# A change to a kernel

A Trainium2 kernel in raw Bass. Each change is traced through the code before it is run; then its result is given, and at the end why.

## The inputs

From the reference program:

~~~python
D_MODEL = 1024
BATCH = 1
SEQ = 256
DEPTH = 2
N_A = DEPTH // 2
N_B = DEPTH - N_A
D_FF = 2816
LRU_WIDTH = D_MODEL
LRU_BLOCKS = 4
LRU_BW = LRU_WIDTH // LRU_BLOCKS
CONV_W = 4
LRU_C = 8.0
N_HEADS = 16
HEAD_DIM = 64
D_ATTN = N_HEADS * HEAD_DIM
Q_BLOCK = 128
EPS = 1e-6
GRID_W = 64
CTX_LEN = 256
FOUR_GROUPS = 4
FOUR_GC = D_MODEL // 8
FOUR_WIDTH = FOUR_GROUPS * FOUR_GC
NA_HEADS = 8
NA_HEAD_DIM = D_MODEL // 16
NA_WIDTH = NA_HEADS * NA_HEAD_DIM
NA_WIN_ROWS = 8
NA_WIN_COLS = 16
POOL_SIZES = (2, 4, 8, 16)
POOL_GC = D_MODEL // len(POOL_SIZES)
MLP_HIDDEN = 4 * D_MODEL
N_MOD = 6
RMS_EPS = 1e-6
N_EVEN = (DEPTH + 1) // 2
N_ODD = DEPTH // 2
_drawn_inputs = setup_inputs
def setup_inputs(seed=0):
    out = dict(first_inputs(seed))
    for name, value in second_inputs(seed + 1).items():
        if name != "x":
            out[name + "_2"] = value
    return out
def setup_inputs(seed=0):
    import zlib
    import numpy as np
    out = dict(_drawn_inputs(seed))
    spreads = {}
    factors = {'ffn1_norm': 8.0,
     'mix_norm': 4.568,
     'a_b_r': 8.0,
     'a_b_i': 8.0,
     'kv_norm': 5.112,
     'k_norm': 8.0,
     'q_norm': 8.0,
     'ffn2_norm': 8.0,
     'norm1_g_2': 7.466,
     'norm2_g_2': 14.7,
     'q_norm_g_2': 24.853,
     'k_norm_g_2': 8.0,
     'rpb_2': 64.0,
     'pool_scale_2': 28.168}
    for name, (base, spread) in spreads.items():
        noise = np.random.default_rng([zlib.crc32(name.encode()), seed]).standard_normal(out[name].shape)
        drawn = base * np.exp(spread * noise) if base else spread * noise
        out[name] = __import__('jax').numpy.asarray(drawn.astype(out[name].dtype))
    for name, factor in factors.items():
        out[name] = (out[name] * factor).astype(out[name].dtype)
    return out
~~~

## The kernel

This version passes the check below. Parts that the changes do not touch are left out, as marked.

~~~python
from contextlib import ExitStack
import numpy as np
from concourse import bass, mybir
F32 = mybir.dt.float32
F32R = mybir.dt.float32r
ALU = mybir.AluOpType
ACT = mybir.ActivationFunctionType
AX_X = mybir.AxisListType.X
P = 128
D = 1024
T = 256
NC = D // P
# ... lines 13 to 17 left out
HD = 64
EPS = 1e-6
NMOD = 6
BIG = -1e30
UNIT = 1024
RING = 8
# ... lines 24 to 26 left out
GROUPS = [(0, 0), (0, 1), (0, 4), (0, 5), (0, 2), (0, 3), (0, 6), (0, 7), (0, 8), (0, 9), (0, 10), (0, 11)]
GROUPS += [(1, _n) for _n in range(12)]
HOME = {"ffn0": range(0, 4), "ffn1": range(4, 8), "ffn2": range(8, 13), "ffn3": range(13, 18), "mlp0": range(18, 22),
        "mlp1": range(22, 24)}
CTX_GROUPS = [[0, 1], [4, 5]]
MODS_AT = {"ffn0": [0] * 6 + [1] * 16, "ffn1": [0] * 6 + [1] * 16, "ffn2": [0] * 4 + [1, 1, 2, 1, 2, 1] + [1] * 12,
# ... lines 33 to 46 left out
PHASES = [("ffn0", 0), ("rec", 8), ("gates", 12), ("wout", 8), ("ffn1", 0),
# ... lines 48 to 55 left out
assert UNITS % RING == 0
# ... lines 57 to 76 left out
assert WHOLE[0] % 2 == 0 and DVE_HI - RING not in MOD_UNIT
# ... lines 78 to 80 left out
SMALL = ["ffn1_0", "ffn1_1", "mix_0", "mix_1", "kv", "ffn2_0", "ffn2_1", "n1_0", "n1_1", "n2_0", "n2_1",
# ... lines 82 to 87 left out
NSMALL = COL["kg"] + 4
CC = {"ident": 0, "ones": 128, "tri": 256, "stick": 384, "colmask": 768}
NCONST = CC["colmask"] + HD
# ... lines 91 to 93 left out
TY = {n: NC * i for i, n in enumerate(["cond", "cond2", "negabs", "e", "den", "q", "q2", "poly", "sp4", "nsp4", "relu",
                                       "G1", "Gc", "G2", "H1", "H2", "Gp", "s", "na", "na_rest", "tok", "tok_scale", "s_third", "s_one", "brh", "bih", "kcol", "kh", "kh1", "kh2", "kh3",
                                       "ky", "ky1", "ky2", "ky3"])}
OPS = {n: i for i, n in enumerate("ffn0 mix0 y ffn1 kv ffn2 mix1 att ffn3 even mixed mlp0 pool mlp1".split())}
ACC = {n: i for i, n in enumerate("ffn0 rec gate wout ffn1 k v ffn2 q wo ffn3 k2 fq2 v2 woe mlp0 pool mlp1".split())}
RD = {n: i for i, n in enumerate("ffn0 rec gate wout ffn1 k v ffn2 wo ffn3 k2 fq2 v2 woe mlp0 pool mlp1".split())}
NORMS = "start ffn0 wout ffn1 ctx ffn2 wo ffn3 woe pool".split()
NRM = {n: i for i, n in enumerate(NORMS)}
NORM_BANK = {n: 0 for n in ("start", "wout", "ctx", "wo", "ffn3", "woe", "pool")}
PE_SUMS = ["ffn3"]
POOL_SUMS = {"ctx": 0}
DVE_SUMS = {n: i for i, n in enumerate(n for n in NORMS if n not in PE_SUMS and n not in POOL_SUMS)}
ROOTS = {n: i for i, n in enumerate(n for n in NORMS if n != "ffn2")}
TS = T + 2
FRONT = {n: i for i, n in enumerate(["wout", "ffn2", "woe", "pool"])}
KCOL = 300
POOL_REACH = [1, 2, 4, 8]
CTX_FROM = 10
ATT_PUMP = [AT["wo"] + 4, AT["wo"] + 6] + [AT["ffn3"] + _g for _g in range(6)]
ATT_LO = [AT["wo"] + _n for _n in (2, 2, 3, 5, 7, 9, 11, 13)]
SUM_HALVES = 3
PLAIN = 4
WIDE = 7
TOKENS = MLS - 2
UP_BANK = [4, 5, 7, 6] + [4 + 2 * (_j % 2) for _j in range(PLAIN, FFS)]
NA_PUMP = [AT["woe"] + _n for _n in (3, 3, 4, 5, 6, 7, 8, 9)]
GATE_UNITS = [AT["gates"] + _n for _n in (0, 1, 2, 4, 8, 9, 10, 11)]
R_UNITS = [AT["gates"] + _n for _n in (3, 6)]
I_UNITS = [AT["gates"] + _n for _n in (5, 7)]
FFN_AT = {f"ffn{_n}": _n for _n in range(4)}
TURN_ORDER = (0, 2, 1, 3)
TURN_AT = {"ffn0": 0, "ffn1": 1, "ffn2": 2, "ffn3": 3, "mlp0": 4, "mlp1": 5}
FF_TOKENS = FFS - 3
STEPS = {"ffn0": 0, "ffn1": FFS, "ffn2": 2 * FFS, "ffn3": 3 * FFS, "mlp0": 4 * FFS, "mlp1": 4 * FFS + MLS}
class Signals:
    def __init__(self, sem):
        self.params_in = sem("params_in")
# ... lines 131 to 136 stand in the diff
        self.poolmat_in = sem("poolmat_in")
# ... lines 138 to 143 stand in the diff
        self.operand_ready = sem("operand_ready")
        self.acc_ready = sem("acc_ready")
        self.acc_read = sem("acc_read")
        self.sq_ready = sem("sq_ready")
        self.pool_sum = sem("pool_sum")
        self.ctx_ssq = sem("ctx_ssq")
        self.ssq_ready = sem("ssq_ready")
        self.ms_psum = sem("ms_psum")
        self.ms_ready = sem("ms_ready")
        self.root_ready = sem("root_ready")
        self.up_ready = sem("up_ready")
        self.up_scaled = sem("up_scaled")
        self.up_copied = sem("up_copied")
        self.both_full = sem("both_full")
        self.both_hi = sem("both_hi")
        self.both_lo = sem("both_lo")
        self.tok_sums = sem("tok_sums")
        self.front_updated = sem("front_updated")
        self.zeros_set = sem("zeros_set")
        self.sums_copied = sem("sums_copied")
        self.up_added = sem("up_added")
        self.gated = sem("gated")
        self.relu_done = sem("relu_done")
        self.shift_hi = sem("shift_hi")
        self.shift_lo = sem("shift_lo")
        self.hid_f32 = sem("hid_f32")
        self.first_down = sem("first_down")
        self.hid_hi_ready = sem("hid_hi_ready")
        self.hid_ready = sem("hid_ready")
        self.cond_silu = sem("cond_silu")
# ... lines 174 to 180 left out
        self.lam_abs = sem("lam_abs")
        self.lam_exp = sem("lam_exp")
# ... lines 183 to 275 left out
def build(nc, stream, x_in, ctx_in, small, consts, late, poolmat, tab, out):
    with ExitStack() as es:
        def sb(name, cols, dt=F32):
            return es.enter_context(nc.sbuf_tensor(name, [P, cols], dt))
        raw = sb("raw", RING * UNIT)
        w_hi = sb("w_hi", RING * UNIT, F32R)
        w_lo = sb("w_lo", RING * UNIT, F32R)
        x_t = sb("x", NC * T)
# ... lines 284 to 288 left out
        prm = sb("prm", NSMALL)
        cst = sb("cst", NCONST)
# ... lines 291 to 297 left out
        x = x_t[:, :].rearrange("p (k t) -> p k t", k=NC)
# ... lines 299 to 306 left out
        tok_home = {"ffn0": buf[2][:, :].rearrange("p (k t) -> p k t", k=4), "ffn1": buf[2][:, :].rearrange("p (k t) -> p k t", k=4), "ffn2": buf[3][:, :].rearrange("p (k t) -> p k t", k=4), "ffn3": buf[2][:, :].rearrange("p (k t) -> p k t", k=4),
# ... lines 308 to 318 left out
        whole = [buf5[:, 0:UNIT], buf5[:, UNIT:2 * UNIT]]
# ... lines 320 to 330 left out
        sp_slots = [buf5[:, 0:n_att], buf5[:, n_att:2 * n_att], nrm[:, 0:n_att]]
        q_tok = [[buf[0][:, 1024:1536], buf[0][:, 1536:2048]], [buf5[:, 1536:2048], buf[3][:, 1536:2048]]]
        eps_ms = buf[4][:, 1536:1792]
        na_slots = [buf5[:, 0:512], buf5[:, 512:1024], nrm[:, 0:512], nrm[:, 512:1024]]
        sp_hi, sp_lo = hid_hi_t[:, 0:n_att], hid_lo_t[:, 0:n_att]
        sp_hif = hid_hi_t[:, 0:n_att].bitcast(F32)
        sum_mats = hid_hi_t[:, n_att:n_att + 2 * P]
        ones_r, tri_r = sum_mats[:, 0:P], sum_mats[:, P:2 * P]
        ident, ones, tri = (cst[:, CC[n]:CC[n] + P] for n in ("ident", "ones", "tri"))
        stick = cst[:, CC["stick"]:CC["stick"] + STICK]
        colmask = cst[:, CC["colmask"]:CC["colmask"] + HD]
        def ck(t, k=NC):
            return t[:, :].rearrange("p (k t) -> p k t", k=k)
        def col(name, k=0, n=1):
            return prm[:, COL[name] + k:COL[name] + k + n]
        def ty(name, k=0, n=1):
            return tiny[:, TY[name] + k:TY[name] + k + n]
        def part(l, n, k=None, c=0):
            if k is None:
                return mod[:, l, NC * n:NC * (n + 1), c]
            return mod[:, l, NC * n + k, c:c + 1]
        def u_lo(k, t0=0, t1=None):
            t1 = t0 + T if t1 is None else t1
            at = 0 if t0 < T else 2 * T
            return u_all[:, k, at + t0:at + t1]
        def half(b):
            return slice(b * 512, (b + 1) * 512)
        def bank2(b):
            return psum[:, b, :].rearrange("p (k t) -> p k t", k=2)
        def over2(row):
            return row.unsqueeze(1).broadcast_to([P, 2, T])
        def sem(name):
            return es.enter_context(nc.semaphore(name))
        S = Signals(sem)
        raw_landed = [sem(f"raw_landed{n}") for n in range(RING // 2)]
        tab_in = [sem(f"tab_in{n}") for n in range(2)]
        block = es.enter_context(nc.Block())
# ... lines 368 to 384 stand in the diff
                    load(slot, stream[i * (RING // 2) + slot])
            sp.wait_ge(S.out_done, 5 * 16)
        @block.gpsimd
        def _(pool):
            gp = nc.gpsimd
            def sum_squares(n):
                m = POOL_SUMS[NORMS[n]]
                for b in range(1, 4):
                    pool.wait_ge(S.sq_ready, 4 * n + b + 1)
                    if b > 1:
                        pool.wait_ge(S.pool_sum, 3 * m + b - 1)
                    a = buf[4][:, half(0)]
                    gp.tensor_tensor(a, a, buf[4][:, half(b)], ALU.add).then_inc(S.pool_sum, 1)
                pool.wait_ge(S.pool_sum, 3 * m + 3)
                gp.tensor_tensor(buf[4][:, 0:T], buf[4][:, 0:T], buf[4][:, T:2 * T], ALU.add).then_inc(S.ctx_ssq, 1)
            def group_sum(acc, done, count, dst, landed, landings):
                gp.partition_all_reduce(mod_row[:, :], acc, P, bass.bass_isa.ReduceOp.add).then_inc(done, 1)
                pool.wait_ge(done, count)
                pool.dma_start(dst, mod_row[0:1, :].rearrange("o (p m) -> o p m", m=4)).then_inc(landed, 16)
                pool.wait_ge(landed, 16 * landings)
            def softplus_lo(g):
                if g > SUM_HALVES:
                    pool.wait_ge(S.cum_ready, g)
                pool.wait_ge(S.sp_hi, g - SUM_HALVES + 1)
                gp.tensor_tensor(sp_lo, sp_slots[g % 3], sp_hif, ALU.subtract).then_inc(S.sp_lo, 1)
            def last_unit(g):
                return max(c for c, (group, _) in MOD_UNIT.items() if group == g)
            def sum_groups(name):
                for g in HOME[name]:
                    l, at = GROUPS[g][0], 4 * GROUPS[g][1]
                    pool.wait_ge(S.lo_ready, last_unit(g) + 1)
                    group_sum(mod_acc[MOD_ACC[g]], S.mod_summed, g + 1, mod[:, l, at:at + 4, 0], S.mod_in, g + 1)
                    for f in range(2):
                        if g == CTX_GROUPS[f][-1]:
                            for n in range(2):
                                at = 4 * GROUPS[CTX_GROUPS[f][n]][1]
                                group_sum(ctx_acc[n], S.ctx_summed, 2 * f + n + 1, mod[:, 0, at:at + 4, 1], S.ctx_mod_in, 2 * f + n + 1)
            pool.wait_ge(S.hi_ready, 4)
            pool.dma_start(cst[:, CC["tri"]:], consts[:, CC["tri"]:]).then_inc(S.mixer_consts_in, 16)
            for n, name in enumerate(NORMS):
                if name == "ffn0":
                    sum_groups("ffn0")
                    pool.wait_ge(S.conv_tap, 2 * (CONV - 1) * 4)
                    pool.dma_start(buf5[:, 0:2 * UNIT], stream[WHOLE[0] // 2]).then_inc(S.whole_in, 16)
                if name == "ctx":
                    pool.wait_ge(S.acc_ready, 4 * ACC["wout"] + 4)
                    pool.dma_start(buf[3][:, :], ctx_in).then_inc(S.ctx_in, 16)
                    sum_groups("ffn1")
                if name == "woe":
                    sum_groups("ffn2")
                    for g in range(SUM_HALVES, NC):
                        softplus_lo(g)
                    sum_groups("ffn3")
                    pool.wait_ge(S.acc_ready, 4 * ACC["ffn3"] + 4)
                    pool.dma_start(buf5[:, 0:NLATE], late).then_inc(S.late_in, 16)
                    pool.dma_start(buf[2][:, 0:TABW], tab[0]).then_inc(tab_in[0], 16)
                    pool.wait_ge(S.mixed_lo, 4)
                    pool.dma_start(buf[4][:, 0:TABW], tab[1]).then_inc(tab_in[1], 16)
                if name == "pool":
                    pool.wait_ge(S.na_max, 16)
                    pool.dma_start(buf[2][:, :], poolmat).then_inc(S.poolmat_in, 16)
                    sum_groups("mlp0")
                if name in POOL_SUMS:
                    sum_squares(n)
            sum_groups("mlp1")
        @block.scalar
        def _(act):
            sc = nc.scalar
            nxt = [0]
            def split_hi(c):
                if c in MOD_UNIT or c in WHOLE or c == DVE_HI:
                    return
# ... lines 457 to 462 stand in the diff
                if before:
                    act.wait_ge(S.unit_used, SPLIT[before[0]] + 1)
                u = slice(slot * UNIT, (slot + 1) * UNIT)
                sc.activation(w_hi[:, u], raw[:, u], ACT.Copy).then_inc(S.hi_ready, 1)
            def pump_to(last):
                while nxt[0] <= min(last, UNITS - 1):
                    split_hi(nxt[0])
                    nxt[0] += 1
            def pump_one(last):
                if nxt[0] <= min(last, UNITS - 1):
                    split_hi(nxt[0])
# ... lines 474 to 481 stand in the diff
                if k == 0 and name in FRONT:
                    act.wait_ge(S.front_updated, FRONT[name] + 1)
                else:
                    x_updated(name, k // 2)
            def square(n, src, b):
                if b == 0 and n:
                    act.wait_ge(S.ms_psum, n)
                sc.activation(buf[4][:, half(b)], src[:, half(b)], ACT.Square).then_inc(S.sq_ready, 1)
            def root(name):
                act.wait_ge(S.ms_ready, NRM[name] + 1)
                sc.activation(root_t[:, 0:T], ms[:, 0:T], ACT.Sqrt).then_inc(S.root_ready, 1)
            def gain_operand(gain, name, norm=True, early=0, t0=0):
                for b in range(4):
                    for k in (2 * b, 2 * b + 1):
                        column_updated(name, k)
                        sc.activation(u_hi[:, k, t0:t0 + T], x[:, k, :], ACT.Identity, scale=col(gain, k))\
                          .then_inc(S.operand_hi, 1)
                    if norm:
                        square(NRM[name], x_t, b)
                pump_to(early - 1)
                if norm and name in ROOTS:
                    root(name)
            def norm_only(name, early=0):
                for b in range(4):
                    x_updated(name, b)
                    square(NRM[name], x_t, b)
                pump_to(early - 1)
                root(name)
            def normed_operand(n, shift):
                for k in range(NC):
# ... lines 512 to 518 left out
            def swiglu(name):
# ... lines 520 to 533 left out
                for j in range(FFS - 2):
                    hidden(j, unit_at(name, "down", j) if j >= 2 else 0)
                    pump_to(c0 + RING + j if j < 2 else unit_at(name, "down", j))
# ... lines 537 to 553 left out
            def mlp_operand(name, gain, b):
                mlp_hi(name, gain, b)
                square(NRM[name], x_t, b)
            def sqrelu(name):
# ... lines 558 to 560 left out
                def pumped(j):
                    return min(unit_at(name, "up", j + 1) + 1 + RING + int(MODS_AT[name][j + 1] > 0), last - 1 - 2 * (j == MLS - 2)) if j + 1 < MLS else last - 1
# ... lines 563 to 579 left out
                    act.wait_ge(S.both_full, NC * m + k + 1)
                    sc.activation(m_both[:, k, 0:T], ck(buf[3])[:, k, :], ACT.Identity, bias=part(m, 3, k)).then_inc(S.both_hi, 1)
                relu(0)
                relu(1)
                hi(0)
                pump_to(c0 + RING - 1)
                relu(2)
                hi(1)
                pump_to(c0 + 9)
                hi(2)
                pump_to(pumped(2))
                for j in range(3, MLS):
                    (relu if j < WIDE else copy_sums)(j)
                    if j < MLS - 2:
                        pump_one(pumped(j))
                    hi(j)
                    if j == MLS - 2:
                        for i in range(4):
                            copy_tokens(name, i)
                    pump_to(pumped(j))
                    if j < 5:
                        for k in range(4 * j - 12, 4 * j - 8):
                            both_hi(k)
                    if name == "mlp0" and j == 8:
                        sc.activation(ps_hi, part(1, 0).unsqueeze(2).broadcast_to([P, NC, 2]), ACT.Copy)\
                          .then_inc(S.pool_shift_hi, 1)
            def first_hi(b):
                x_updated("start", b)
                for k in (2 * b, 2 * b + 1):
                    sc.activation(u_hi[:, k, 0:T], x[:, k, :], ACT.Identity, scale=col("ffn1_0", k))\
# ... lines 610 to 622 stand in the diff
            swiglu("ffn0")
            gain_operand("mix_0", "ffn0", early=AT["rec"] + AHEAD)
            pump_to(AT["gates"] + 6)
            xc = ck(buf[0])
            act.wait_ge(S.mod_summed, HOME["ffn0"][-1] + 1)
            act.wait_ge(S.ctx_summed, 2)
            for b in range(4):
                act.wait_ge(S.acc_read, 4 * RD["rec"] + b + 1)
                for k in (2 * b, 2 * b + 1):
                    sc.activation(xc[:, k, :], pad[:, k, 0:T], ACT.Identity, bias=col("cb", k), scale=col("cw0", k))\
                      .then_inc(S.conv_first, 1)
            r, ig, tn = ck(buf[2]), ck(buf[3]), ck(buf[4])
            def xc_hi(b):
                act.wait_ge(S.conv_tap, 2 * (CONV - 1) * (b + 1))
                sc.activation(u_hi[:, 2 * b:2 * b + 2, T:2 * T], xc[:, 2 * b:2 * b + 2, :], ACT.Copy)\
                  .then_inc(S.xc_hi, 1)
            def r_gate(n):
                if n == 0:
                    act.wait_ge(S.lam_ready, 4)
                act.wait_ge(S.r_ready, n + 1)
                for k in (2 * n, 2 * n + 1):
                    sc.activation(r[:, k, :], bank2(n)[:, k % 2, :], ACT.Tanh, bias=ty("brh", k), scale=0.5).then_inc(S.r_read, 1)
            def i_gate(n):
                act.wait_ge(S.i_ready, n + 1)
                for k in (2 * n, 2 * n + 1):
                    sc.activation(ig[:, k, :], bank2(n)[:, k % 2, :], ACT.Tanh, bias=ty("bih", k), scale=0.5).then_inc(S.i_read, 1)
            def r_tanh(n):
                if n == 0:
                    act.wait_ge(S.ms_psum, NRM["ffn0"] + 1)
                act.wait_ge(S.r_read, 2 * n + 2)
                for k in (2 * n, 2 * n + 1):
                    sc.activation(tn[:, k, :], r[:, k, :], ACT.Tanh, bias=ty("sp4", k), scale=ty("sp4", k)).then_inc(S.lru_tanh, 1)
            def decay(n):
                act.wait_ge(S.lru_tanh, 2 * n + 2)
                for k in (2 * n, 2 * n + 1):
                    sc.activation(r[:, k, :], r[:, k, :], ACT.Exp, bias=ty("nsp4", k), scale=ty("nsp4", k)).then_inc(S.lru_decay, 1)
# ... lines 659 to 740 left out
            def q_roots(h):
# ... lines 742 to 745 left out
                sc.activation(root, root, ACT.Exp, scale=0.5).then_inc(S.q_root, 1)
# ... lines 747 to 762 left out
            def decay_rest(g):
                d = sp_slots[g % 3]
                act.wait_ge(S.z_abs, g + 1)
                sc.activation(d, d, ACT.Exp, scale=-1.0).then_inc(S.e_ready, 1)
# ... lines 767 to 779 left out
            def weights(g):
                act.wait_ge(S.w_arg, g + 1)
                z = z_slots[g % 4]
                sc.activation(z, z, ACT.Exp).then_inc(S.w_ready, 1)
# ... lines 784 to 868 left out
            def na_exp(i):
                act.wait_ge(S.na_max, i + 1)
                e, a = na_slots[i % 4], 4 * (i % 4)
                sc.activation(e, e, ACT.Exp, bias=ty("na", a + 1), scale=-1.0, accum_out=ty("na", a + 2)).then_inc(S.na_e, 1)
# ... lines 873 to 910 left out
            for b in range(4):
# ... lines 912 to 914 left out
                sc.activation(buf[4][:, half(b)], x_t[:, half(b)], ACT.Square).then_inc(S.tok_sq, 1)
# ... lines 916 to 923 left out
            mlp_hi("pool", "H2", 0)
            for b in range(4):
                if b < 3:
                    mlp_hi("pool", "H2", b + 1)
                square(NRM["pool"], x_t, b)
            pump_to(AT["mlp1"] + AHEAD + 1)
            root("pool")
            sqrelu("mlp1")
            for b in range(3):
                act.wait_ge(S.acc_read, 4 * RD["mlp1"] + 2 * b + 2)
                act.dma_start(out[:, half(b)], x_t[:, half(b)]).then_inc(S.out_done, 16)
            for k in (NC - 2, NC - 1):
                act.wait_ge(S.acc_read, 4 * RD["mlp1"] + k + 1)
                act.dma_start(out[:, k * T:(k + 1) * T], x_t[:, k * T:(k + 1) * T]).then_inc(S.out_done, 16)
        def sum_of(name, n):
            if name == "mlp1" and n in (0, 7):
                return bank2(4 if n == 0 else 5)[:, 0, :]
            return bank2(n // 2)[:, n % 2, :]
        @block.vector
        def _(dve):
            ve = nc.vector
            nxt = [0]
            chain = [0]
            def link(ins):
                chain[0] += 1
                ins.then_inc(S.dve_chain, 1)
                dve.wait_ge(S.dve_chain, chain[0])
            def split_lo(c):
                if c in MOD_UNIT:
                    modulate(c, *MOD_UNIT[c])
                    return
                u = slice((c % RING) * UNIT, (c % RING + 1) * UNIT)
                if c in WHOLE:
                    dve.wait_ge(raw_landed[c % RING // 2], 16 * (c // RING + 1))
                    dve.wait_ge(S.lo_ready, c)
                    dve.sem_inc(S.lo_ready, 1)
                    return
                if c == DVE_HI:
                    dve.wait_ge(raw_landed[c % RING // 2], 16 * (c // RING + 1))
                    dve.wait_ge(S.unit_used, SPLIT[c - RING] + 1)
                    ve.tensor_copy(w_hi[:, u], raw[:, u]).then_inc(S.hi_by_dve, 1)
                    dve.wait_ge(S.hi_by_dve, 1)
                dve.wait_ge(S.hi_ready, SPLIT[c] - (c >= DVE_HI))
                ve.tensor_tensor(w_lo[:, u], raw[:, u], w_hi[:, u].bitcast(F32), ALU.subtract).then_inc(S.lo_ready, 1)
            macs = [0]
            def accumulate(acc, w, k, which):
                c = ty("cond", 2 * k + which)
                if k == 0:
                    return ve.tensor_scalar(acc, w, c, None, ALU.mult)
                return ve.scalar_tensor_tensor(acc, w, c, acc, ALU.mult, ALU.add)
            def mac_done(ins):
                macs[0] += 1
                ins.then_inc(S.mod_mac, 1)
            def modulate(c, g, q):
                dve.wait_ge(raw_landed[(c % RING) // 2], 16 * (c // RING + 1))
                if g == 0 and q == 0:
                    dve.wait_ge(S.cond_silu, 1)
                if q == 0 and MOD_FREE[g]:
                    dve.wait_ge(S.mod_summed, MOD_FREE[g])
                f = 0 if g in CTX_GROUPS[0] else 1
                ctx = g in CTX_GROUPS[f]
                if ctx and q == 0 and f == 1:
                    dve.wait_ge(S.ctx_summed, 2)
                n = CTX_GROUPS[f].index(g) if ctx else None
                acc = mod_acc[MOD_ACC[g]]
                w = [raw[:, (c % RING) * UNIT + kk * 512:(c % RING) * UNIT + (kk + 1) * 512] for kk in range(2)]
                if q:
                    dve.wait_ge(S.lo_ready, c - MOD_BACK[c] + 1)
                mac_done(accumulate(acc, w[0], 2 * q, 0))
                first = macs[0]
                if ctx:
                    mac_done(accumulate(ctx_acc[n], w[0], 2 * q, 1))
                dve.wait_ge(S.mod_mac, first)
                ins = accumulate(acc, w[1], 2 * q + 1, 0)
                if ctx:
                    mac_done(ins)
                    dve.wait_ge(S.mod_mac, first + 1)
                    ins = accumulate(ctx_acc[n], w[1], 2 * q + 1, 1)
                ins.then_inc(S.lo_ready, 1)
            def pump_to(last):
                while nxt[0] <= min(last, UNITS - 1):
                    split_lo(nxt[0])
                    nxt[0] += 1
            def pump_one(last):
                if nxt[0] <= min(last, UNITS - 1):
                    split_lo(nxt[0])
                    nxt[0] += 1
            def acc_ready(name, b):
# ... lines 1012 to 1031 left out
            def update_x(name, coef=None, banks=range(4)):
                for b in banks:
# ... lines 1034 to 1038 left out
                    if coef is None or isinstance(coef, float):
                        ins = ve.scalar_tensor_tensor(x_t[:, half(b)], psum[:, b, :], coef or 1.0, x_t[:, half(b)],
# ... lines 1041 to 1046 left out
            def gain_operand_lo(op, gain, first=0, end=NC):
                for k in range(first, end):
                    dve.wait_ge(S.operand_hi, NC * OPS[op] + k + 1)
                    ve.scalar_tensor_tensor(u_lo(k), x[:, k, :], col(gain, k), u_hif[:, k, 0:T],
                                            ALU.mult, ALU.subtract).then_inc(S.operand_ready, 1)
# ... lines 1052 to 1058 left out
            def update_and_operand(name, op, gain, coef, t0=0):
# ... lines 1060 to 1063 left out
                for b in range(5):
# ... lines 1065 to 1068 left out
                    elif b < 4:
                        acc_ready(name, b)
                        ve.scalar_tensor_tensor(x_t[:, half(b)], psum[:, b, :], coef, x_t[:, half(b)],
# ... lines 1072 to 1077 left out
            def update_first(name, op, gain, coef, t0=0):
                def update(b):
                    acc_ready(name, b)
                    ve.scalar_tensor_tensor(x_t[:, half(b)], psum[:, b, :], coef, x_t[:, half(b)], ALU.mult, ALU.add)\
# ... lines 1082 to 1117 left out
            def decay_rates():
                dve.wait_ge(S.lam_exp, 1)
# ... lines 1120 to 1131 left out
            def swiglu(name):
# ... lines 1133 to 1151 left out
                for j in range(FFS - 2):
                    hidden(j, unit_at(name, "down", j) - 1 if j >= 3 else 0)
                    pump_to(c0 + RING + j if j < 2 else unit_at(name, "down", j) - 1)
                    if name == "ffn2" and CTX_FROM <= j <= CTX_FROM + NC:
                        context_operand(j - CTX_FROM)
                    if name == "ffn0" and j == 4:
# ... lines 1158 to 1171 left out
            def add_bias(l, at, end, c=0):
                link(ve.tensor_tensor(mod[:, l, at:end, c], mod[:, l, at:end, c],
                                      prm[:, COL["bmod"] + 48 * l + at:COL["bmod"] + 48 * l + end], ALU.add))
# ... lines 1175 to 1178 left out
            def sqrelu(name):
# ... lines 1180 to 1183 left out
                def pumped(j):
                    return min(unit_at(name, "up", j + 1) + 1 + RING, last - 1 - 2 * (j == MLS - 2)) if j + 1 < MLS else last - 1
# ... lines 1186 to 1221 left out
                pump_to(c0 + RING - 1)
                squared(1)
                low(1)
                pump_to(c0 + RING)
                pump_to(c0 + 9)
                squared(2)
                pump_to(c0 + 2 + RING)
                low(2)
                pump_to(pumped(2))
                for j in range(3, MLS):
                    if j < WIDE:
                        scaled(j, t2, "s", 4 + 2 * (j % 2))
                    else:
                        added(j)
                    if 3 < j < MLS - 2:
                        pump_one(pumped(j))
                    squared(j)
                    if 3 < j < MLS - 2:
                        pump_one(pumped(j))
                    low(j)
                    if 3 < j < 6:
                        for k in range(4 * j - 16, 4 * j - 12):
                            both_lo(k)
                    if j < 5:
                        for k in range(4 * j - 12, 4 * j - 8):
                            both_full(k)
                    if m and j == MLS - 1:
                        modulation_in(HOME["mlp1"][-1])
                        add_bias(1, 40, 48)
                    pump_to(pumped(j))
                    if name == "mlp0" and j == 9:
# ... lines 1253 to 1258 stand in the diff
            link(ve.tensor_tensor(ty("negabs", n=NC), ty("relu", n=NC), ty("q", n=NC), ALU.add))
# ... lines 1260 to 1268 stand in the diff
            rms("start")
            swiglu("ffn0")
            update_first("ffn0", "mix0", "mix_0", 0.5)
            link(ve.memset(pad[:, :, 0:CONV - 1], 0.0))
            pump_to(AT["rec"] + AHEAD - 1)
            rms("ffn0")
            pump_to(AT["rec"] + 7 + 3)
            pump_to(AT["gates"] + 6)
            for b in range(4):
                acc_ready("rec", b)
                ve.tensor_tensor(pad[:, 2 * b:2 * b + 2, CONV - 1:], bank2(b), over2(rstd[:, :]), ALU.mult)\
                  .then_inc(S.acc_read, 1)
            xc = ck(buf[0])
            def xc_lo(b):
                dve.wait_ge(S.xc_hi, b + 1)
                ve.tensor_tensor(u_lo(slice(2 * b, 2 * b + 2), T), xc[:, 2 * b:2 * b + 2, :],
                                 u_hif[:, 2 * b:2 * b + 2, T:2 * T], ALU.subtract).then_inc(S.xc_lo, 1)
            for b in range(4):
                base = 2 * (CONV - 1) * b
                for tap in range(1, CONV):
                    for kk in range(2):
                        if tap == 1:
                            dve.wait_ge(S.conv_first, 2 * b + kk + 1)
                        else:
                            dve.wait_ge(S.conv_tap, base + 2 * (tap - 2) + kk + 1)
                        k = 2 * b + kk
                        ve.scalar_tensor_tensor(xc[:, k, :], pad[:, k, tap:tap + T], col(f"cw{tap}", k), xc[:, k, :],
                                                ALU.mult, ALU.add).then_inc(S.conv_tap, 1)
                if b:
# ... lines 1298 to 1324 left out
            def y_lo(b):
                dve.wait_ge(S.operand_hi, NC * OPS["y"] + 2 * b + 2)
                ve.tensor_tensor(u_lo(slice(2 * b, 2 * b + 2)), ck(buf[1])[:, 2 * b:2 * b + 2, :],
# ... lines 1328 to 1373 left out
            gain_operand_lo("ffn2", "ffn1_1")
# ... lines 1375 to 1478 left out
            ve.tensor_copy(sum_mats, cst[:, CC["ones"]:CC["ones"] + 2 * P]).then_inc(S.sum_mats, 1)
# ... lines 1480 to 1564 left out
            def na_scores(i):
# ... lines 1566 to 1571 left out
                at = (h % 4) * 6 * HD + (2 - 2 * qt) * HD
                t = tabs[h // 4][:, at:at + T]
                bias = bass.AP(t.tensor, t.offset, [t.ap[0], [TABW - at, 2], [1, T]])
# ... lines 1575 to 1606 left out
            for b in range(5):
# ... lines 1608 to 1611 left out
                elif b == 1:
# ... lines 1613 to 1680 left out
        def _(pe):
            te = nc.tensor
            def unit_ready(c, i=0):
                pe.wait_ge(S.lo_ready, RING * i + c + 1)
# ... lines 1685 to 1688 left out
            def norm_sum(name):
# ... lines 1690 to 1701 left out
                if n == 0:
                    pe.wait_ge(S.consts_in, 16)
# ... lines 1704 to 1707 left out
            def product(dst, c, at, hi, lo, first, last, begins=None):
                w = slice((c % RING) * UNIT + at, (c % RING) * UNIT + at + P)
# ... lines 1710 to 1723 left out
            def second_unit(c, dst):
                at = (c % RING) * UNIT
                pe.wait_ge(S.hi_ready, SPLIT[c])
                for k in range(NC):
                    w = slice(at + k * P, at + (k + 1) * P)
# ... lines 1729 to 1734 left out
                for k in range(NC):
                    ins = te.matmul(dst, w_lo[:, at + k * P:at + (k + 1) * P], u_hi[:, k, 0:T], start=False, stop=k == NC - 1,
# ... lines 1737 to 1783 left out
            def wide_hi(c, i, bank, both=u_both):
                at = (c % RING) * UNIT
                pe.wait_ge(S.hi_ready, (RING - 2) * i + SPLIT[c] - (c >= DVE_HI))
                for k in range(NC):
                    ins = te.matmul(bank2(bank), w_hi[:, at + k * P:at + (k + 1) * P], both[:, k, :], start=k == 0, stop=False,
# ... lines 1789 to 1792 left out
            def wide_lo(c, i, bank, at_half=1, hi=u_hi):
                at = (c % RING) * UNIT
                unit_ready(c, i)
                for k in range(NC):
                    ins = te.matmul(bank2(bank)[:, at_half, :], w_lo[:, at + k * P:at + (k + 1) * P], hi[:, k, 0:T], start=False,
# ... lines 1798 to 1813 left out
            def token_products(b, c, hi, lo, first, last, begins):
                w = slice((c % RING) * UNIT + (b % 2) * 512, (c % RING) * UNIT + (b % 2 + 1) * 512)
                t = slice((b // 2) * P, (b // 2 + 1) * P)
# ... lines 1817 to 1830 left out
            def swiglu(name, norm, free=lambda: None):
                c0, h0, a0 = AT[name], STEPS[name], FFN_AT[name] * (FFS - PLAIN)
                def down(j, slot, c, i=0, last=False):
                    pe.wait_ge(S.hid_ready, h0 + j + 1)
                    one_k(c, i, ff_hi[:, slot, :], ff_lo[:, slot, :], 0, False, last)
                def down_tokens(j, slot, c, i=0, first=False, last=False):
                    pe.wait_ge(S.hid_ready, h0 + j + 1)
                    unit_ready(c, i)
                    for b in TURN_ORDER:
                        ins = token_products(b, c, ff_hi[:, slot, :], ff_lo[:, slot, :], first, last, b == 0)
# ... lines 1841 to 1844 left out
                if name == "ffn0":
# ... lines 1846 to 1945 left out
            pe.wait_ge(S.x_front_in, 16)
            busy(4)
            swiglu("ffn0", "start")
            project("rec", "mix0", 0, lambda b: read("ffn0", b), hooks={2: lambda: norm_sum("ffn0")})
            pe.wait_ge(S.ms_ready, NRM["ffn0"] + 1)
# ... lines 1951 to 1996 left out
            def token_product(dst, c, at, k, tt, first, last, t0=0):
                w, t = slice((c % RING) * UNIT + at, (c % RING) * UNIT + at + 512), slice(t0 + tt * P, t0 + (tt + 1) * P)
# ... lines 1999 to 2080 left out
            def sums_after(g):
# ... lines 2082 to 2085 left out
                te.matmul(bank2(4), tri, s[:, :, 0:T], start=True, stop=False, skip_group_check=True)
# ... lines 2087 to 2089 left out
                te.matmul(psum[:, 5, 0:T].rearrange("p (h c) -> p h c", h=2), tri, s[:, :, T:STICK], start=True, stop=True,
# ... lines 2091 to 2106 left out
            def attend(g):
                pe.wait_ge(S.w_ready, g + 1)
                for part_, (v0, at, end) in enumerate(((0, 0, T), (D, T, STICK))):
                    for h in range(2):
                        p0, f = HD * h, (2 * g + h) * HD
                        w = z_slots[g % 4][:, h * STICK + at:h * STICK + end]
# ... lines 2113 to 2151 left out
            for tt in range(2):
                for k in range(NC):
                    at = ((AT["k2"] + k // 2) % RING) * UNIT + (k % 2) * 512
                    w, t, dst = slice(at, at + 512), slice(T + tt * P, T + (tt + 1) * P), psum[:, 4 + tt, :]
# ... lines 2156 to 2167 left out
            def turn_keys2():
                read("k2", 3)
                for m in range(4):
                    for j in range(4):
                        at = (j + 2) % 4 * P
                        ins = te.transpose(psum[:, 4 + m, at:at + P], buf[4][:, j * 512 + m * P:j * 512 + (m + 1) * P], ident)
                    ins.then_inc(S.k2_turned, 1)
            def turn_queries2():
                pe.wait_ge(S.q2_scaled, 2)
                pe.wait_ge(S.dft1_out, 4)
                for b in range(2):
                    for m in range(4):
                        chunk, tt = 2 * b + m // 2, m % 2
                        at = 1024 + tt * 512 + chunk * P
                        ins = te.transpose(psum[:, 4 + b, m * P:(m + 1) * P], buf[0][:, at:at + P], ident)
                    ins.then_inc(S.q2_turned, 1)
            dftc = buf5[:, 1024:1024 + 2 * P]
            def token_dft(g):
# ... lines 2186 to 2191 left out
                for qt in range(2):
                    at = qt * 512
                    ins = te.matmul(psum[:, 4 + g % 2, :], buf[4][:, at + g * P:at + (g + 1) * P],
                                    buf5[:, at:at + 512], start=qt == 0, stop=qt == 1)
# ... lines 2196 to 2330 left out
            def pool_block(dst, g, at, hi, lo, first):
                c = AT["pool"] + g // 2
                w = slice((c % RING) * UNIT + ((g % 2) * 4 + at * 2) * P, (c % RING) * UNIT + ((g % 2) * 4 + at * 2 + 2) * P)
                ins = te.matmul(dst, hi, w_hi[:, w], start=first, stop=False, skip_group_check=True)
                te.matmul(dst, lo, w_hi[:, w], start=False, stop=False, skip_group_check=True)
                return ins, te.matmul(dst, hi, w_lo[:, w], start=False, stop=at == 1, skip_group_check=True)
            def pool_channels(g, halves=(0, 1)):
                if g % 2 == 0:
                    unit_ready(AT["pool"] + g // 2)
                for kk in halves:
                    k = 2 * g + kk
                    operand("pool", k)
                    for qt in range(2):
                        t = slice(qt * P, (qt + 1) * P)
# ... lines 2345 to 2390 left out
def weight_stream(w):
    units = np.zeros((UNITS, P, UNIT), np.float32)
# ... lines 2393 to 2396 left out
    def blocks(m):
        return m.reshape(2, 2, 2, P, 2, P).transpose(0, 3, 1, 2, 4, 5).reshape(2, P, UNIT)
    def halves(m):
        return m.reshape(4, 2, P, 512).transpose(0, 2, 1, 3).reshape(4, P, UNIT)
    mods = w["w_mod_2"].reshape(2, 4, 2, P, 12, 4, P).transpose(0, 4, 1, 3, 2, 6, 5).reshape(-1, P, UNIT)
# ... lines 2402 to 2434 left out
    return units.reshape(UNITS // 2, 2, P, UNIT).transpose(0, 2, 1, 3).reshape(UNITS // 2, P, 2 * UNIT)
def by_feature(v):
    return v.reshape(NC, P).T
def small_params(w):
    prm = np.zeros((P, NSMALL), np.float32)
# ... lines 2440 to 2443 left out
    for n, v in enumerate(vectors):
        prm[:, NC * n:NC * (n + 1)] = by_feature(v)
    prm[:, COL["cond"]:COL["cond"] + 2 * NC:2] = by_feature(w["c_2"][0])
    prm[:, COL["cond"] + 1:COL["cond"] + 2 * NC:2] = by_feature(w["c_ctx_2"])
    prm[:, COL["bmod"]:COL["bmod"] + 96] = w["b_mod_2"].reshape(96, P).T
    for name, v in (("kg", w["k_norm"]), ("qg", w["q_norm"][0]), ("kg2", w["k_norm_g_2"][0]),
                    ("qg2", w["q_norm_g_2"][0])):
        prm[:HD, COL[name]] = v
        prm[HD:, COL[name]] = v
    return prm
def shape_constants():
    p = np.arange(P)
    cst = np.zeros((P, NCONST), np.float32)
    cst[:, CC["ident"]:CC["ident"] + P] = np.eye(P)
    cst[:, CC["ones"]:CC["ones"] + P] = 1.0
    cst[:, CC["tri"]:CC["tri"] + P] = p[:, None] >= p[None, :]
    diagonal = np.where(p[:, None] < p[None, :], 0.0, BIG)
    cst[:, CC["stick"]:CC["stick"] + P] = diagonal
    cst[:, CC["stick"] + T:CC["stick"] + STICK] = diagonal
# ... lines 2463 to 2465 left out
    cst[:, CC["colmask"]:CC["colmask"] + HD] = np.tile(np.where(window, 0.0, BIG), (2, 1))
# ... lines 2467 to 2480 left out
    return cst, late, pools
def bias_windows(rpb):
# ... lines 2483 to 2485 left out
    for c in range(64):
        at = 64 + 15 - c
        rows = wide[:, :, at:at + 64]
# ... lines 2489 to 2491 left out
def kernel(**inputs):
# ... lines 2493 to 2497 left out
    cst, late, poolmat = shape_constants()
    arrays = {"stream": weight_stream(w), "x_in": tokens(w["x"][0]), "ctx_in": tokens(w["ctx_2"][0]),
              "small": small_params(w), "consts": cst, "late": late, "poolmat": poolmat, "tab": bias_windows(w["rpb_2"][0])}
# ... lines 2501 to 2509 left out
~~~

## The check

Each version is built for the chip and then run in the instruction-level simulator with its race detector on. The run must end, and the outputs must be finite and agree with the reference within bounds. A version can fail by a data race, a semaphore race, a deadlock, NaN or inf, wrong values, a read of memory that it has not written, or a refusal by the build. The simulator fills memory that was never written with NaN and refuses most reads of bytes that still belong to an earlier tile.

## Change 1, to the kernel above

~~~diff
--- before.py
+++ after.py
@@ -131,6 +131,8 @@
         self.consts_in = sem("consts_in")
         self.mixer_consts_in = sem("mixer_consts_in")
         self.x_front_in = sem("x_front_in")
+        self.first_gain_in = sem("first_gain_in")
+        self.x_second_in = sem("x_second_in")
         self.x_rest_in = sem("x_rest_in")
         self.ctx_in = sem("ctx_in")
         self.late_in = sem("late_in")
@@ -138,6 +140,7 @@
         self.out_done = sem("out_done")
         self.hi_ready = sem("hi_ready")
         self.first_unit_in = sem("first_unit_in")
+        self.third_unit_in = sem("third_unit_in")
         self.lo_ready = sem("lo_ready")
         self.unit_used = sem("unit_used")
         self.operand_hi = sem("operand_hi")
@@ -368,17 +371,20 @@
         @block.sync
         def _(sp):
             sp.dma_start(raw[:, 0:UNIT], stream[0][:, 0:UNIT]).then_inc(S.first_unit_in, 16)
-            sp.dma_start(prm[:, :], small).then_inc(S.params_in, 16)
-            sp.dma_start(x_t[:, 0:1024], x_in[:, 0:1024]).then_inc(S.x_front_in, 16)
+            sp.dma_start(prm[:, 0:NC], small[:, 0:NC]).then_inc(S.first_gain_in, 16)
+            sp.dma_start(x_t[:, 0:512], x_in[:, 0:512]).then_inc(S.x_front_in, 16)
+            sp.dma_start(x_t[:, 512:1024], x_in[:, 512:1024]).then_inc(S.x_second_in, 16)
             sp.dma_start(x_t[:, 1024:2048], x_in[:, 1024:2048]).then_inc(S.x_rest_in, 16)
             sp.dma_start(raw[:, UNIT:2 * UNIT], stream[0][:, UNIT:2 * UNIT]).then_inc(raw_landed[0], 16)
+            sp.dma_start(raw[:, 2 * UNIT:3 * UNIT], stream[1][:, 0:UNIT]).then_inc(S.third_unit_in, 16)
+            sp.dma_start(raw[:, 3 * UNIT:4 * UNIT], stream[1][:, UNIT:2 * UNIT]).then_inc(raw_landed[1], 16)
+            sp.dma_start(prm[:, NC:], small[:, NC:]).then_inc(S.params_in, 16)
+            sp.dma_start(cst[:, 0:CC["tri"]], consts[:, 0:CC["tri"]]).then_inc(S.consts_in, 16)
             def load(pair, src, i=0):
                 slot = pair % (RING // 2)
                 sp.dma_start(raw[:, 2 * slot * UNIT:2 * (slot + 1) * UNIT], src).then_inc(raw_landed[slot], 16)
-            for pair in range(1, RING // 2):
+            for pair in range(2, RING // 2):
                 load(pair, stream[pair])
-                if pair == 1:
-                    sp.dma_start(cst[:, 0:CC["tri"]], consts[:, 0:CC["tri"]]).then_inc(S.consts_in, 16)
             with sp.Fori(1, UNITS // RING) as i:
                 for slot in range(RING // 2):
                     sp.wait_ge(S.lo_ready, RING * i + 2 * slot + 2 - RING)
@@ -457,6 +463,8 @@
                 slot = c % RING
                 if c == 0:
                     act.wait_ge(S.first_unit_in, 16)
+                elif c == 2:
+                    act.wait_ge(S.third_unit_in, 16)
                 else:
                     act.wait_ge(raw_landed[slot // 2], 16 * (c // RING + 1))
                 before = [n for n in range(c - RING, -1, -RING) if n not in MOD_UNIT and n not in WHOLE]
@@ -474,8 +482,8 @@
                     nxt[0] += 1
             def x_updated(name, b):
                 if name == "start":
-                    act.wait_ge(S.x_front_in if b < 2 else S.x_rest_in, 16)
-                    act.wait_ge(S.params_in, 16)
+                    act.wait_ge(S.x_rest_in if b > 1 else S.x_second_in if b else S.x_front_in, 16)
+                    act.wait_ge(S.first_gain_in, 16)
                 else:
                     act.wait_ge(S.acc_read, 4 * RD[name] + b + 1)
             def column_updated(name, k):
@@ -610,13 +618,13 @@
                       .then_inc(S.operand_hi, 1)
             sc.preload_act_table_set("exp_and_others")
             pump_to(0)
-            act.wait_ge(S.lam_abs, 1)
-            sc.activation(ty("e", n=NC), ty("negabs", n=NC), ACT.Exp).then_inc(S.lam_exp, 1)
             for b in range(4):
                 first_hi(b)
             pump_to(3)
             for b in range(4):
                 square(0, x_t, b)
+            act.wait_ge(S.lam_abs, 1)
+            sc.activation(ty("e", n=NC), ty("negabs", n=NC), ACT.Exp).then_inc(S.lam_exp, 1)
             pump_to(7)
             root("start")
             sc.activation(ty("cond", n=16), col("cond", n=16), ACT.Silu).then_inc(S.cond_silu, 1)
@@ -1253,6 +1261,9 @@
                         dve.wait_ge(S.pool_shift_hi, 1)
                         ve.tensor_tensor(ps_lo, part(1, 0).unsqueeze(2).broadcast_to([P, NC, 2]), ps_hif, ALU.subtract).then_inc(S.pool_shift_lo, 1)
             ve.memset(zeros.bitcast(F32), 0.0).then_inc(S.zeros_set, 1)
+            pump_to(0)
+            gain_operand_lo("ffn0", "ffn1_0")
+            pump_to(3)
             dve.wait_ge(S.params_in, 16)
             link(ve.tensor_scalar(ty("relu", n=NC), col("lam", n=NC), -1.0, 0.0, ALU.mult, ALU.max))
             link(ve.tensor_scalar(ty("q", n=NC), col("lam", n=NC), 0.0, None, ALU.max))
@@ -1260,9 +1271,6 @@
             ve.tensor_scalar(ty("negabs", n=NC), ty("negabs", n=NC), -1.0, None, ALU.mult).then_inc(S.lam_abs, 1)
             ve.tensor_scalar(ty("brh", n=NC), col("br", n=NC), 0.5, None, ALU.mult).then_inc(S.lam_ready, 1)
             ve.tensor_scalar(ty("bih", n=NC), col("bi", n=NC), 0.5, None, ALU.mult).then_inc(S.lam_ready, 1)
-            pump_to(0)
-            gain_operand_lo("ffn0", "ffn1_0")
-            pump_to(3)
             for b in range(4):
                 add_squares("start", b)
             pump_to(7)
~~~

### Trace

Step 1. The hunks in order.
- Signals: adds `first_gain_in` and `x_second_in`.
- Signals: adds `third_unit_in`.
- `block.sync`: `prm` is loaded in two pieces (0:NC and NC:). The front of `x_t` is loaded in two pieces (0:512 and 512:1024). Ring pair 1 is loaded as unit 2 (`third_unit_in`) and unit 3 (`raw_landed[1]`). The `cst` load leaves the loop, which now starts at pair 2.
- `split_hi`: c == 2 waits `third_unit_in`.
- `x_updated("start", b)`: chooses among three x semaphores and waits `first_gain_in` in place of `params_in`.
- ACT prologue: the wait on `lam_abs` and the Exp into `ty("e")` move behind `first_hi`, `pump_to(3)` and the squares.
- DVE prologue: `pump_to(0)`, `gain_operand_lo("ffn0", "ffn1_0")` and `pump_to(3)` move ahead of `wait_ge(S.params_in, 16)` and the lam work.

Step 2. Semaphore count. The printed and omitted lines between 129 and 275 leave room for at most about 146 `sem(...)` lines. `raw_landed` gives 4, `tab_in` 2 and the change 3, so about 155 in all. The Trainium skill's overview gives 256 per NeuronCore. What the builder reserves for itself is not printed, but the margin is about 100.

Step 3. Do the split loads cover the same bytes? `stream` is returned as (UNITS//2, P, 2*UNIT), so `stream[1][:, 0:UNIT]` is unit 2 and goes to raw columns 2048:3072. `stream[1][:, UNIT:2*UNIT]` is unit 3 and goes to 3072:4096. The loop then loads pairs 2 and 3 into 4096:8192, so no slot is missed or written twice. `prm` 0:8 and 8:NSMALL are disjoint and complete. `x_t` 0:512, 512:1024 and 1024:2048 make up 8*256 = 2048 columns. Sizes match on both sides of each copy, the partition dimension is 128, and the last dimension is contiguous. The 32-byte rows of the gain load are below the size for line rate, which costs time only.

Step 4. Ring waits, first trips. `split_hi(0)` waits `first_unit_in`. c = 1 waits `raw_landed[0] >= 16`, which only the unit-1 DMA has raised. c = 2 waits `third_unit_in >= 16`, and c = 3 waits `raw_landed[1] >= 16`, raised only by the unit-3 DMA. No two DMAs in flight share a semaphore here, which is the hazard the DMA page describes.

Does DVE read unit 2 without its own wait? `split_lo(2)` waits `hi_ready` at `SPLIT[2]`; ACT issued that increment on the activation that read raw slot 2 after `third_unit_in`. The read is ordered through ACT.

Could unit 2 be a modulation unit, for which `modulate` would wait `raw_landed[1]`, no longer a signal of its landing? The MOD_UNIT table is left out. However, Pool starts with `wait_ge(S.hi_ready, 4)` and `MODS_AT["ffn0"]` opens with six zeros, so nothing printed suggests modulation among the first four units.

Step 5. Ring waits, later trips. For i = 1, slot = 1, SP waits `lo_ready >= 8 + 2 + 2 - 8 = 4`. That puts the lo passes of units 0 to 3 behind it, and with them ACT's reads and both first landings. Only then does pair 5 raise `raw_landed[1]` from 16 to 32. Unit 10 waits 16 * (10 // 8 + 1) = 32, and so does unit 11. At i = 2 the total is 48, matching units 18 and 19. The semaphore still gains 16 per ring trip, through to the last one.

Step 6. x on ACT. `first_hi(b)` reads x columns 2b and 2b+1, which are `x_t[:, 512*b:512*(b+1)]`. b = 0 waits `x_front_in` for 0:512, b = 1 waits `x_second_in` for 512:1024, and b = 2 and 3 wait `x_rest_in`. The square of each half follows all these waits on the same queue. The conditional `x_rest_in if b > 1 else x_second_in if b else x_front_in` yields exactly this.

Step 7. Is `col("ffn1_0", k)` inside `prm[:, 0:NC]`? `SMALL` lists "ffn1_0" first, and `small_params` fills `prm[:, NC * n:NC * (n + 1)]` for n = 0 first. So k = 0..7 fall in columns 0..7, which `first_gain_in` guards.

Step 8. Who reads `prm[:, NC:]` on ACT now that ACT does not wait on `params_in`? The first such read is `col("cond", n=16)` in the Silu. Ahead of it on ACT stands `act.wait_ge(S.lam_abs, 1)`. DVE raises `lam_abs` on an instruction after its own `wait_ge(S.params_in, 16)`, so the DMA precedes the Silu through DVE. The later `mix_0`, `cb` and `cw0` reads follow on the same ACT queue.

Step 9. DVE's moved block. `gain_operand_lo` waits `operand_hi >= k + 1` for k = 0..7 (`OPS["ffn0"]` = 0). ACT raises that count after waiting x and the gain, so DVE's reads of `x`, `col` and `u_hif` are ordered through ACT. The `link` counter is advanced in emission order; the moved block contains no `link`, so its values are unchanged. The lam lines still follow `params_in`, and the per-partition gain operand is the same form as before.

Step 10. Does the new order cross waits? ACT does unit 0 hi, eight operands, units 1 to 3 hi and four squares, all needing only DMAs for ring trip 0. `square(0, ...)` skips its `ms_psum` wait because n is 0. ACT then waits `lam_abs`. DVE does lo 0, eight lows, lo 1 to 3, then lam, and needs only ACT steps ahead of ACT's wait. `add_squares` follows lam and finds the squares already issued. SP issues all prologue loads without waits. The Exp precedes `swiglu("ffn0")`, where the `lam_exp` consumer is reached at the earliest. No cycle forms.

Step 11. The PE line `pe.wait_ge(S.x_front_in, 16)` followed by `busy(4)`. This signal formerly covered `x_t` 0:1024 and now covers 0:512. Does `busy` read beyond 512? Its body is left out. The TensorE page limits a moving operand to 512 columns, so a warm-up starting at column 0 would stay inside the first piece, but the printed lines cannot confirm this. It remains open.

Step 12. The `cst` load keeps `consts_in` at 16, and the PE waits it before the first norm sum. Pool's load from CC["tri"] on is disjoint. `x_rest_in` still signals the same bytes.

Step 13. Weighing. Every printed access stays ordered, counts keep their totals, and no cycle appears. The riskiest new accesses are the parameter reads on ACT, closed by `act.wait_ge(S.lam_abs, 1)` ahead of the Silu. The one unclosed place is the operand of `busy(4)` behind the narrowed `x_front_in`; if it reached past column 512, a data race would come first. The forecast is a pass.

Verdict before the run: it passes the check (chance of passing: 87 in 100).

### Result

The version passed the check.

## Why change 1 passed

A near version failed with a semaphore race:

~~~text
SemaphoreRace: Activation (I-311) waits for semaphore $249 raw_landed1 >= 16, which can be met by SP (I-58) (incremented it to 16) and also by SP (I-59) (incremented it to 32): on hardware the wait may pass after either.
~~~

From that version to this one (the hunks that bear on the fault; 2 others are left out):

~~~diff
--- before.py
+++ after.py
@@ -141,4 +141,5 @@
         self.hi_ready = sem("hi_ready")
         self.first_unit_in = sem("first_unit_in")
+        self.third_unit_in = sem("third_unit_in")
         self.lo_ready = sem("lo_ready")
         self.unit_used = sem("unit_used")
@@ -364,6 +365,4 @@
         def sem(name):
             return es.enter_context(nc.semaphore(name))
-        def landings(c):
-            return 16 * (c // RING + 1 + int(c % RING // 2 == 1 and c != 2))
         S = Signals(sem)
         raw_landed = [sem(f"raw_landed{n}") for n in range(RING // 2)]
@@ -377,7 +376,7 @@
             sp.dma_start(x_t[:, 512:1024], x_in[:, 512:1024]).then_inc(S.x_second_in, 16)
             sp.dma_start(x_t[:, 1024:2048], x_in[:, 1024:2048]).then_inc(S.x_rest_in, 16)
-            for n in range(1, 4):
-                at = slice(n % 2 * UNIT, (n % 2 + 1) * UNIT)
-                sp.dma_start(raw[:, n * UNIT:(n + 1) * UNIT], stream[n // 2][:, at]).then_inc(raw_landed[n // 2], 16)
+            sp.dma_start(raw[:, UNIT:2 * UNIT], stream[0][:, UNIT:2 * UNIT]).then_inc(raw_landed[0], 16)
+            sp.dma_start(raw[:, 2 * UNIT:3 * UNIT], stream[1][:, 0:UNIT]).then_inc(S.third_unit_in, 16)
+            sp.dma_start(raw[:, 3 * UNIT:4 * UNIT], stream[1][:, UNIT:2 * UNIT]).then_inc(raw_landed[1], 16)
             sp.dma_start(prm[:, NC:], small[:, NC:]).then_inc(S.params_in, 16)
             sp.dma_start(cst[:, 0:CC["tri"]], consts[:, 0:CC["tri"]]).then_inc(S.consts_in, 16)
@@ -465,6 +464,8 @@
                 if c == 0:
                     act.wait_ge(S.first_unit_in, 16)
+                elif c == 2:
+                    act.wait_ge(S.third_unit_in, 16)
                 else:
-                    act.wait_ge(raw_landed[slot // 2], landings(c))
+                    act.wait_ge(raw_landed[slot // 2], 16 * (c // RING + 1))
                 before = [n for n in range(c - RING, -1, -RING) if n not in MOD_UNIT and n not in WHOLE]
                 if before:
~~~

The weakest place is the landing of ring pair 1, now split into two DMAs that SP issues back to back with no wait between them. If both raised one semaphore, a count of 16 would not say which unit had landed.

The near version did that. Its loop raised `raw_landed[n // 2]` for n = 2 and n = 3. Its `landings(2)` gives 16 * (0 + 1 + 0) = 16, and `landings(3)` gives 32. The message names that shape: Activation I-311 waits for `raw_landed1 >= 16`, which SP I-58 or I-59 can meet. These are the unit-2 and unit-3 loads, the first two DMAs to raise it.

The rule comes from the message, and the DMA skill page agrees: engine completions of a later DMA can fill the count of an earlier one.

Here unit 2 raises only `S.third_unit_in`, and `elif c == 2:` waits for it. Unit 3 alone lifts `raw_landed[1]` to 16. The next load of that slot waits for `lo_ready >= 4` before lifting it to 32, so the formula `16 * (c // RING + 1)` still fits units 10 and 11.

The delayed parameters are kept safe separately: `act.wait_ge(S.lam_abs, 1)` precedes the Silu's read, and DVE raises that signal after its `params_in` wait.

On a chip. No chip run of this version is shown, and a pass in the simulator leaves that open.

The trace in hindsight. Step 4 decided the case by giving each early landing its own semaphore, and step 5 closed the later trips: 8 + 2 + 2 - 8 = 4, then 32 and 48.

Step 2's bound rested on left-out lines (146 + 4 + 2 + 3 = 155). Its margin of about 100 is not borne out: the message numbers `raw_landed1` as $249, close to the last of 256, so few numbers may be left. Step 4's exclusion of unit 2 from `MOD_UNIT` and step 10's place for the `lam_exp` consumer were partly inferred, since the table and the call of `decay_rates` are not printed.

Step 11 left `busy(4)` open. The pass shows that the simulator's race detector found no unordered read there; the body remains unseen.

To carry over. When one load is split into several DMAs that may be in flight together, check that no wait for the first piece alone uses a semaphore that the second also raises, and that the later waits on that semaphore still have the right totals.
